# A change to a kernel

A Trainium2 kernel in raw Bass. Each change is traced through the code before it is run; then its result is given, and at the end why.

## The inputs

From the reference program:

~~~python
D_MODEL = 1024
BATCH = 1
SEQ = 512
DEPTH = 1
DEC_BATCH = 8
DEC_SEQ = 8
PAST_LEN = 1024
PAGE_SIZE = 128
HEAD_DIM = 64
ATTN_HEADS = 8
DILATED_GROUPS = ((128, 1), (512, 4), (2048, 16))
N_GROUPS = 3
ATTN_WIDTH = ATTN_HEADS * HEAD_DIM
RWKV_HEADS = 8
RWKV_WIDTH = RWKV_HEADS * HEAD_DIM
DECAY_LORA = 64
ICLR_LORA = 64
GATE_LORA = 128
D_FF = 2816
Q_BLOCK = 128
RMS_EPS = 1e-6
LN_X_EPS = 64e-5
ATTN_COLS = N_GROUPS * 3 * ATTN_WIDTH
SHIFT_SPLITS = (RWKV_WIDTH, 2 * RWKV_WIDTH, 3 * RWKV_WIDTH, 3 * RWKV_WIDTH + DECAY_LORA, 3 * RWKV_WIDTH + DECAY_LORA + ICLR_LORA)
SHIFT_COLS = 3 * RWKV_WIDTH + DECAY_LORA + ICLR_LORA + GATE_LORA
GATE_COLS = 2 * D_MODEL
IN_COLS = ATTN_COLS + SHIFT_COLS + GATE_COLS
kernel_name = 'hybrid_dilated_rwkv7_decoder_step'
~~~

The reference program's inputs, by name, type and shape:

~~~text
x_prompt: float32 [1, 512, 1024]
x_sample: float32 [8, 8, 1024]
cache_kv_w128: float32 [1, 8, 128, 2, 8, 64]
cache_kv_w512: float32 [1, 8, 512, 2, 8, 64]
cache_kv_w2048: float32 [1, 8, 1024, 2, 8, 64]
state_wkv: float32 [1, 8, 8, 64, 64]
state_shift: float32 [1, 8, 1792]
ffn1_norm: float32 [1, 1024]
ffn1_w_gate: float32 [1, 1024, 2816]
ffn1_w_up: float32 [1, 1024, 2816]
ffn1_w_down: float32 [1, 2816, 1024]
mix_norm: float32 [1, 1024]
w_in: float32 [1, 1024, 8448]
attn_q_norm: float32 [1, 3, 64]
attn_k_norm: float32 [1, 3, 64]
rwkv_mu: float32 [1, 1792]
rwkv_w0: float32 [1, 512]
rwkv_w_lora_up: float32 [1, 64, 512]
rwkv_a0: float32 [1, 512]
rwkv_a_lora_up: float32 [1, 64, 512]
rwkv_g_lora_up: float32 [1, 128, 512]
rwkv_k_k: float32 [1, 512]
rwkv_k_a: float32 [1, 512]
rwkv_r_k: float32 [1, 8, 64]
rwkv_ln_gain: float32 [1, 512]
rwkv_ln_bias: float32 [1, 512]
w_branch_attn: float32 [1, 512, 1024]
w_branch_rwkv: float32 [1, 512, 1024]
w_out: float32 [1, 1024, 1024]
ffn2_norm: float32 [1, 1024]
ffn2_w_gate: float32 [1, 1024, 2816]
ffn2_w_up: float32 [1, 1024, 2816]
ffn2_w_down: float32 [1, 2816, 1024]
~~~

## The kernel

This version passes the check below. Parts that the changes do not touch are left out, as marked.

~~~python
from contextlib import ExitStack
import numpy as np
import concourse.bass as bass
from concourse import mybir
F32 = mybir.dt.float32
F32R = mybir.dt.float32r
ALU = mybir.AluOpType
ACT = mybir.ActivationFunctionType
AX = mybir.AxisListType
D, FF = 1024, 2816
SEQ, DB, DS = 512, 8, 8
NS = DB * DS
# ... lines 13 to 18 left out
DH = 64
# ... lines 20 to 23 left out
C0 = float(np.exp(-0.5))
CH = 64
NCH = SEQ // CH
# ... lines 27 to 34 left out
_n = 0
for _name, _w in (("g1", 8), ("gm", 8), ("g2", 8), ("mu", 14), ("w0", 4), ("a0", 4), ("kk", 4), ("ka", 4), ("rk", 4),
                  ("lng", 4), ("lnb", 4), ("qg", 3), ("kg", 3), ("slp", 8), ("sls", 4), ("eps", 3), ("lnc", 4)):
    COLS[_name] = _n
    _n += _w
# ... lines 40 to 47 stand in the diff
NCONST = _n
CFIRST = 3 * 128
XL = KD // 2
PIECE = (15, 18, 16)
N_PIECE = 8 + 28 + 64
QKV_ORDER = ((0, 0), (0, 1), (1, 2), (2, 2), (1, 0), (1, 1), (2, 0), (2, 1), (0, 2))
WARM = 3
FILL = {"norm": 5, "tokens": (10, 1, 0, 0), "bonus": 0, "level": (1, 1, 1, 1, 0), "mv": 2, "xk": 2, "chunk": (1, 1, 1, 1, 1, 1, 1, 1)}
LEVELS = ("m4", "m8", "m16", "m32", "m64")
NMASK = 512 + NKEY
def constants():
    c = np.zeros((128, NCONST), np.float32)
# ... lines 60 to 65 stand in the diff
    put("ones", np.ones((128, 128)))
# ... lines 67 to 77 stand in the diff
    put("IU8", (t // DS == s // DS) & (t <= s))
    put("seq", (np.arange(64)[:, None] // DS == np.arange(8)[None, :]))
    reset = np.ones(NT)
    reset[0:SEQ:CH] = 0
    reset[SEQ::DS] = 0
    put("reset", np.broadcast_to(reset, (128, NT)))
    m = np.zeros((128, NMASK), np.float32)
    def negdist(dist, ok):
        return np.where(ok, -dist, NEG)
    res, sub = np.arange(128)[:, None] // 32, np.arange(128)[:, None] % 32
    key = np.arange(32)[None, :]
# ... lines 89 to 93 left out
    key = np.arange(128)[None, :]
# ... lines 95 to 97 left out
    row = np.arange(128)
    b, tt = (row // 16)[:, None], (row % 8)[:, None]
    o = 512
    for g in range(3):
# ... lines 102 to 104 left out
        kb, kt = (np.arange(64) // 8)[None, :], (np.arange(64) % 8)[None, :]
# ... lines 106 to 108 left out
def sample_positions(g):
    p = np.arange(PASTS[g])
# ... lines 111 to 113 left out
        self.eng, self.sem, self.base, self.k = eng, sem, 0, 0
# ... lines 115 to 129 left out
def build(nc, t):
    ctx = ExitStack()
    sems = {}
    def sem(name):
        if name not in sems:
            sems[name] = ctx.enter_context(nc.semaphore(name))
        return sems[name]
    def sb(c, name, shape, dt=F32):
        return c.enter_context(nc.sbuf_tensor(name, shape, dt))
    with ctx:
# ... lines 140 to 145 left out
        ps = ctx.enter_context(nc.psum_tensor("ps", [128, 8, 512], F32))
# ... lines 147 to 149 left out
        def K(name, rows=128):
            o, w = KCOL[name]
            return con[0:rows, o:o + w]
# ... lines 153 to 167 left out
        with ExitStack() as c:
            LR, LM, ZZ, XX, XT = ([sb(c, "%s%d" % (n, h), [128, 512]) for h in range(2)]
# ... lines 170 to 175 left out
            FM = sb(c, "fm", [128, 5, NT])
            KA, BH, KH, RH, UV = (FM[:, i] for i in range(5))
            TOK = sb(c, "tok", [128, 4, 4, 128])
            MV, W1 = sb(c, "mv", [128, 4, 128]), sb(c, "w1", [128, 4, 128])
            XK, UU = sb(c, "xk", [128, 512]), sb(c, "uu", [128, 4, 128])
            ST, XTK, GG = sb(c, "st", [128, NCH + 1, DH]), sb(c, "xtk", [128, 4, 128]), sb(c, "gg", [128, 2, 4, 128])
# ... lines 182 to 209 left out
        SLR, SLM, SZZ, SXX, SXT, SNK, SMK, SNB, SMV, SW1 = (a[0:64, :] for a in (
            LR[0], LM[0], ZZ[0], XX[0], XT[0], LM[1], ZZ[1], LR[1], XX[1], XT[1]))
        SUU = flat(W1)[0:64]
        TOS = [a[0:64, 0:512] for a in (CC, CX, EM, EP)]
        SPREAD = [[a[0:64, 0:512] for a in p] for p in ((UR, UK), (PR[0], PR[1]))]
        SXK, SU0 = XK[:, 0:256], SW[:, 0:256]
        SST = TOK[:, :, :, :].rearrange("p a t n -> p a (t n)")
# ... lines 217 to 227 left out
        def split_hi(act, P, par_, words):
# ... lines 229 to 231 left out
            nc.scalar.activation(w_hi[par_][:, 0:words], w_raw[par_][:, 0:words], ACT.Copy).then_inc(hi_done, 1)
# ... lines 233 to 248 left out
        def three_pass(par_, a_hi, a_lo, k0, nk, b, ready=None):
            for k in range(nk):
                if ready is not None and k >= ready[2]:
# ... lines 252 to 257 left out
        def keep_warm(bank, n):
            for _ in range(n):
                nc.tensor.matmul(ps[0:64, bank, 0:128], K("ident")[:, 0:64], K("ones"), start=True, stop=True)
# ... lines 261 to 290 left out
                last = nc.tensor.matmul(ps[:, 4 + c, 0:HC], K("ones"), SQ[m][q][:, c * HC:(c + 1) * HC], start=start, stop=stop)
            last.then_inc(sem("sq_summed"), 1)
        def units_and_squares(pe, m, P0, one):
# ... lines 294 to 296 left out
            with pe.Fori(1, 4) as j:
# ... lines 298 to 302 left out
        def splits_and_squares(act, m, P0, words):
# ... lines 304 to 309 left out
            with act.Fori(1, 3) as j:
# ... lines 311 to 321 left out
        def norm_act(act, own, m):
# ... lines 323 to 327 left out
            for k in range(KD):
                act.wait_ge(sem("hf_ready"), 8 * m + k + 1)
                nc.scalar.activation(h_hi[:, k, :], hf[k % 2][:, :], ACT.Copy).then_inc(sem("h_hi_ready"), 1)
# ... lines 331 to 350 left out
        def ffn_pe(pe, f, P0):
            def up(half, j0):
                with pe.Fori(j0, HALF) as j:
                    P = P0 + 15 * half + j
                    unit(pe, P, 0)
                    unit(pe, P, 1)
            def down(half):
                first = P0 + 15 * half + HALF
                done = HALF * (2 * f + half)
# ... lines 360 to 363 left out
                if (f, half) == (0, 1):
                    units_and_squares(pe, 1, first, one)
                else:
                    with pe.Fori(0, 4) as j:
# ... lines 368 to 375 left out
        def ffn_act(act, f, P0):
            def pair(P, j, words):
# ... lines 378 to 383 left out
                nc.scalar.activation(g_hi[:, j, :], gt[:, :], ACT.Copy).then_inc(sem("g_hi_ready"), 1)
                act.drain()
            def up(half):
                with act.Fori(0, HALF - 1) as j:
                    pair(P0 + 15 * half + j, j, W8)
                pair(P0 + 15 * half + HALF - 1, HALF - 1, W11)
            def down(half):
                first = P0 + 15 * half + HALF
                with act.Fori(1, 4) as j:
# ... lines 393 to 401 left out
            else:
                with act.Fori(0, 2) as half:
                    up(half)
                    down(half)
        def ffn_dve(dve, f, P0):
            with dve.Fori(0, 2) as half:
                with dve.Fori(0, HALF) as j:
                    P, G = P0 + 15 * half + j, HALF * (2 * f + half) + j
# ... lines 410 to 418 left out
                with dve.Fori(0, 4) as j:
                    P = P0 + 15 * half + HALF + j
                    for q in range(2):
                        dve.wait_ge(unit_done, 2 * P + q + 1)
                        dve.wait_ge(evac[q], P)
                        nc.vector.scalar_tensor_tensor(two(x[:, 2 * j + q, :]), bank2(2 * q), 0.5, two(x[:, 2 * j + q, :]),
                                                       ALU.mult, ALU.add).then_inc(evac[q], 1)
                        dve.drain()
        def ffn_pool(pool, P0):
            with pool.Fori(0, 2) as half:
                with pool.Fori(0, HALF) as j:
                    for q in range(2):
                        split_lo(pool, P0 + 15 * half + j, q, W8)
                with pool.Fori(0, 4) as j:
                    for q in range(2):
                        split_lo(pool, P0 + 15 * half + HALF + j, q, W11)
# ... lines 435 to 438 left out
        def ffn_sp(sp, P0, w8_0, w11_0):
            def some(half, j0, j1, down):
                def one(j):
                    for q in range(2):
                        if down:
                            load_unit(sp, P0 + 15 * half + HALF + j, q, t["w11"][w11_0 + 8 * half + 2 * j + q], W11)
                        else:
                            load_unit(sp, P0 + 15 * half + j, q, t["w8"][w8_0 + 22 * half + 2 * j + q], W8)
                    if down:
                        copy_cache(sp, 0 if P0 == 0 else 1, 4 * half + j)
                    else:
                        copy_cache(sp, 2, (-1 if P0 == 0 else 21) + 11 * half + j)
                with sp.Fori(j0, j1) as j:
# ... lines 452 to 459 left out
            else:
                with sp.Fori(0, 2) as half:
                    some(half, 0, HALF, False)
                    some(half, 0, 4, True)
# ... lines 464 to 473 left out
        def rows_of(h):
            return slice(64 * h, 64 * h + 64)
        def tile_of(a, T, h):
            return a[64 * h:64 * h + 64, T * 128:(T + 1) * 128]
        def rwkv_pe(pe):
# ... lines 479 to 485 stand in the diff
                        unit(pe, P, q)
                    filled = 0
                    def fill(slices):
                        nonlocal filled
                        for _ in range(slices):
                            P, q = gate_units((cc, c2))[filled // KD]
# ... lines 492 to 498 left out
                    pe.wait_ge(sem("lora_w%d" % c2), 16 * (cc + 1))
# ... lines 500 to 508 left out
                    for c in range(2):
                        last = nc.tensor.matmul(ps[:, 6 + c, 0:HC], K("bones"), TT[:, c * HC:(c + 1) * HC], start=True, stop=True)
                    last.then_inc(sem("kk_norm"), 1)
                    for a, arr, need in ((0, KA, 1), (1, BH, 2), (2, KH, 3), (3, UV, 4)):
# ... lines 513 to 516 left out
                        for T in range(4):
                            last = nc.tensor.transpose(ps[:, 4 + a, T * 128:(T + 1) * 128], arr[:, T * 128:(T + 1) * 128], K("ident"))
# ... lines 519 to 522 left out
                    for c in range(2):
                        last = nc.tensor.matmul(ps[:, 4 + c, 0:HC], K("bones"), TT[:, c * HC:(c + 1) * HC], start=True, stop=True)
# ... lines 525 to 538 left out
                    def read(n, h):
                        kind, a, d = counts[n]
                        if kind == "A":
                            pe.wait_ge(sem("mat_a%d" % h), N_A * ct + a)
                        else:
# ... lines 544 to 560 stand in the diff
                        for h in range(2):
                            bank_free(n, h)
                            if lv == 0:
                                pe.wait_ge(sem("inv_init%d" % h), ct + 1)
                            else:
                                read(n - 1, h)
                                pe.wait_ge(sem("lm_ready%d" % h), 4 * ct + lv)
                            product(n, h, cols(LM[h]), cols(XT[h]))
                        if lv < 4:
                            for h in range(2):
                                read(n, h)
                                bank_free(n + 1, h)
                                product(n + 1, h, cols(ZZ[h]), cols(XX[h]))
                            for h in range(2):
                                bank_free(n + 2, h)
                                product(n + 2, h, cols(XX[h]), cols(ZZ[h]))
                            n += 3
                        else:
                            for h in range(2):
                                read(n, h)
                                bank_free(n + 1, h)
                                product(n + 1, h, cols(XX[h]), cols(ZZ[h]))
                            n += 2
# ... lines 584 to 616 stand in the diff
                    for T in range(4):
                        for e in range(2):
                            tok = slice(64 * e, 64 * e + 64)
# ... lines 620 to 628 stand in the diff
                            for h in range(2):
                                o = ps[rows_of(h), IN_BANK[e], 64 * T:64 * T + 64]
                                nc.tensor.matmul(o, TOK[rows, 2, T, rows_of(h)], TOK[rows, 3, T, rows_of(h)], start=(T == 0),
                                                 stop=False, skip_group_check=True)
                                last = nc.tensor.matmul(o, TOK[rows, 1, T, rows_of(h)], W1[rows, T, rows_of(h)], start=False, stop=False,
# ... lines 634 to 637 left out
                    for ch in range(1, NCH):
                        e, T = ch % 2, ch // 2
                        pe.wait_ge(sem("st_ready"), 1 + NCH * ct + ch)
                        nc.tensor.matmul(ps[:, IN_BANK[e], 64 * T:64 * T + 64], GG[:, e, T, :], ST[:, ch, :], start=False, stop=True,
                                         skip_group_check=True).then_inc(sem("ds_done"), 1)
                        if ch == 1:
                            for h in range(2):
                                rows = rows_of(h)
                                for k in range(4):
                                    nc.tensor.matmul(ps[rows, 5, k * 128:(k + 1) * 128], TOK[:, 3, k, rows],
                                                     LM[h][:, k * 128:(k + 1) * 128], start=(k == 0), stop=False, skip_group_check=True)
                        for h in range(2):
# ... lines 650 to 662 stand in the diff
                        pe.wait_ge(sem("u_ready"), 2 * ct + h + 1)
                        for T in range(4):
                            last = nc.tensor.matmul(ps[rows, 5, T * 128:(T + 1) * 128], UU[:, T, rows], LR[h][:, T * 128:(T + 1) * 128],
                                                    start=False, stop=True, skip_group_check=True)
                    last.then_inc(sem("o_done"), 1)
        def rwkv_act(act, own):
            def take(P, q, n, e, tile):
# ... lines 670 to 672 left out
                nc.scalar.activation(two(PR[q][:, :]), bank2(2 * q), ACT.Copy).then_inc(evac[q], 1)
                act.drain()
                act.wait_ge(evac[q], P + 1)
                nc.scalar.activation(SH[:, tile, :], PR[q][:, SEQ - 1:NT:DS], ACT.Copy).then_inc(sem("shift_kept"), 1)
# ... lines 677 to 686 left out
            with act.Fori(0, 2) as cc:
                own.enter(cc, 2 * 4)
                for c2 in range(2):
                    ct = 2 * cc + c2
                    for P, q, n in rw_units((cc, c2)):
                        take(P, q, n, 2 + 6 * cc + 3 * c2 + n, 4 * n + ct)
                    def gate_out(n):
                        P, q = gate_units((cc, c2))[n]
# ... lines 695 to 697 left out
                        nc.scalar.activation(two(GS[q][:, :]), bank2(2 * q), ACT.Copy).then_inc(evac[q], 1)
# ... lines 699 to 707 left out
                    nc.scalar.activation(TT[:, :], KA, ACT.Square).then_inc(sem("kk_sq"), 1)
# ... lines 709 to 718 left out
                    for a in range(2):
                        act.wait_ge(sem("tr_done"), 4 * ct + a + 1)
                        nc.scalar.activation(TOK[:, a].rearrange("p t n -> p (t n)"), ps[:, 4 + a, :], ACT.Copy).then_inc(sem("tok_a"), 1)
                        act.drain()
                    gate_out(1)
                    act.wait_ge(sem("fm_ready"), 4 * ct + 4)
                    nc.scalar.activation(SV[:, ct], FM[:, :, SEQ:NT], ACT.Copy)
                    own(nc.scalar.activation(SVP[:, ct], EP[:, SEQ + DS - 1:NT:DS], ACT.Copy))
# ... lines 727 to 739 stand in the diff
                    act.drain()
                    act.wait_ge(sem("xtk_done"), ct + 1)
                    nc.scalar.activation(XTK[:, :, :].rearrange("p t n -> p (t n)"), ps[:, 5, :], ACT.Copy).then_inc(sem("xtk_evac"), 1)
                    act.drain()
# ... lines 744 to 749 stand in the diff
                    act.wait_ge(sem("o_done"), ct + 1)
                    nc.scalar.activation(o_rw[:, ct, 0:SEQ], ps[:, 5, :], ACT.Copy).then_inc(sem("o_evac"), 1)
                    act.drain()
                    gate_out(3)
# ... lines 754 to 759 left out
        def rwkv_dve(dve, own):
# ... lines 761 to 763 left out
            V.memset(ST[:, 0, :], 0.0).then_inc(sem("st_ready"), 1)
            dve.drain()
            dve.wait_ge(sem("rw_loaded"), 32)
            def mix(P, q, out, mu, tile):
# ... lines 768 to 774 left out
                V.scalar_tensor_tensor(out, out, mu, p[:, :], ALU.mult, ALU.add).then_inc(sem("mixed"), 1)
# ... lines 776 to 778 left out
            with dve.Fori(0, 2) as cc:
                own.enter(cc, RW_OWN)
                for c2 in range(2):
                    ct = 2 * cc + c2
                    for (P, q, n), out in zip(rw_units((cc, c2)), (UR[:, :], UK[:, :], UV)):
                        mix(P, q, out, P1("mu", 4 * n + ct), 4 * n + ct)
                    dve.wait_ge(sem("mixed"), 2 + 3 * (ct + 1))
                    V.tensor_scalar(KA, UK[:, :], P1("kk", ct), None, ALU.mult).then_inc(sem("kkr_ready"), 1)
                    dve.drain()
                    dve.wait_ge(sem("gates_ready"), ct + 1)
                    own(V.tensor_tensor_scan(CC[:, :], K("reset"), SW[:, :], 0.0, ALU.mult, ALU.add))
                    V.tensor_tensor(CX[:, :], CC[:, :], SW[:, :], ALU.subtract).then_inc(sem("cum_ready"), 1)
                    dve.drain()
                    own(V.tensor_scalar(BH, AA[:, :], 1.0, P1("ka", ct), ALU.subtract, ALU.mult))
                    own(V.scalar_tensor_tensor(UK[:, :], BH, 1.0, UK[:, :], ALU.add, ALU.mult))
                    rsqrt_dve(own, dve, RS_CT + ct + 1, bank2(6), SW[:, :], TT[:, :], 1)
                    own(V.scalar_tensor_tensor(TT[:, :], KA, back(1), SW[:, :], ALU.mult, ALU.mult))
                    dve.wait_ge(sem("exps_ready"), ct + 1)
                    V.tensor_tensor(KA, TT[:, :], CX[:, :], ALU.mult).then_inc(sem("fm_ready"), 1)
                    dve.drain()
                    own(V.tensor_tensor(TT[:, :], TT[:, :], AA[:, :], ALU.mult))
                    V.scalar_tensor_tensor(BH, TT[:, :], -1.0, EM[:, :], ALU.mult, ALU.mult).then_inc(sem("fm_ready"), 1)
                    dve.drain()
                    V.tensor_tensor(KH, UK[:, :], EM[:, :], ALU.mult).then_inc(sem("fm_ready"), 1)
# ... lines 803 to 807 left out
                    for a in range(2, 4):
                        dve.wait_ge(sem("tr_done"), 4 * ct + a + 1)
                        V.tensor_copy(TOK[:, a].rearrange("p t n -> p (t n)"), ps[:, 4 + a, :]).then_inc(sem("tok_d"), 1)
                        dve.drain()
                    dve.wait_ge(sem("bonus_sum"), ct + 1)
# ... lines 813 to 821 stand in the diff
                        dve.drain()
                        n_d[h] += 1
                    def my(h):
                        dve.wait_ge(sem("mat_d%d" % h), N_D * ct + n_d[h])
                    dve.wait_ge(sem("x_kept"), 16)
                    for h in range(2):
                        dve.wait_ge(sem("mat_done%d" % h), NPROD * ct + 2)
# ... lines 829 to 837 stand in the diff
                    for lv in range(5):
                        n = 2 + 3 * lv
                        if lv < 4:
                            for h in range(2):
                                dve.wait_ge(sem("mat_done%d" % h), NPROD * ct + n + 1)
                                V.tensor_tensor(by_tile(LM[h][:, :]), by_tile(LR[h][:, :]), mask(LEVELS[lv + 1]), ALU.mult)\
                                    .then_inc(sem("lm_ready%d" % h), 1)
                                dve.drain()
                            for h in range(2):
                                dve.wait_ge(sem("mat_done%d" % h), NPROD * ct + n + 3)
                                if lv == 0:
# ... lines 849 to 869 stand in the diff
                        ins = V.tensor_tensor(GG[rows, :, :, rows], ps[rows, 5:7, :].rearrange("p e (t n) -> p e t n", n=128)[:, :, :, rows],
                                              K("id2")[rows].unsqueeze(1).unsqueeze(1).to_broadcast([64, 2, 4, DH]), ALU.add)
                    ins.then_inc(sem("gg_evac"), 1)
                    dve.drain()
                    dve.wait_ge(sem("inflow_done"), ct + 1)
                    for ch in range(NCH):
                        e, T = ch % 2, ch // 2
                        if ch:
                            dve.wait_ge(sem("ds_done"), (NCH - 1) * ct + ch)
                        V.tensor_scalar(ST[:, ch + 1, :], ps[:, IN_BANK[e], 64 * T:64 * T + 64], EP[:, 64 * ch + 63:64 * ch + 64], None,
# ... lines 880 to 882 left out
                    for h in range(2):
                        dve.wait_ge(sem("u_done"), 2 * ct + h + 1)
                        V.tensor_tensor(UU[:, :, rows_of(h)], ps[:, 6 + h, 0:256].rearrange("p (t n) -> p t n", n=DH),
                                        W1[:, :, rows_of(h)], ALU.add).then_inc(sem("u_ready"), 1)
# ... lines 887 to 894 left out
        def rwsam_pe(pe):
            def heads(bank, lhs, rhs, where=mc):
                for ct, h in HEADS:
                    last = nc.tensor.matmul(ps[0:64, bank, where(ct, h)], lhs(ct, h), rhs(ct, h), start=True, stop=True)
                last.then_inc(sem("smat"), 1)
            def scores(bank, a, b):
                for ct, h in HEADS:
                    last = nc.tensor.matmul(ps[0:64, bank + h, 64 * ct:64 * ct + 64], SV[rows_of(h), ct, a, :], SV[rows_of(h), ct, b, :],
# ... lines 903 to 908 left out
            for i, a in enumerate((0, 1, 2, 4)):
                for ct in range(CT):
                    last = nc.tensor.transpose(ps[0:64, 4 + i, 128 * ct:128 * ct + 128], SV[:, ct, a, :], K("ident"))
# ... lines 912 to 931 left out
            for ct, h in HEADS:
                last = nc.tensor.matmul(ps[rows_of(h), 5, 64 * ct:64 * ct + 64], TOS[0][:, hc(ct, h)], SXT[:, mc(ct, h)],
# ... lines 934 to 939 left out
            for ct, h in HEADS:
                for b in range(DB):
                    c = slice(64 * ct + 8 * b, 64 * ct + 8 * b + 8)
                    last = nc.tensor.matmul(ps[rows_of(h), 6, c], SST[rows_of(h), ct, 64 * b:64 * b + 64], SXK[rows_of(h), c],
# ... lines 944 to 946 left out
            for ct in range(CT):
                last = nc.tensor.transpose(ps[0:64, 7, 128 * ct:128 * ct + 128], SU0[:, 64 * ct:64 * ct + 64], K("ident"))
            last.then_inc(sem("smat"), 1)
            pe.wait_ge(sem("s_dve"), 6)
            for h in range(2):
                for ct in range(CT):
                    o = ps[rows_of(h), 4, 64 * ct:64 * ct + 64]
                    nc.tensor.matmul(o, SUU[:, hc(ct, h)], SNB[:, mc(ct, h)], start=(ct == 0), stop=False, skip_group_check=True)
                    nc.tensor.matmul(o, TOS[3][:, hc(ct, h)], SNK[:, mc(ct, h)], start=False, stop=True, skip_group_check=True)
                    for b in range(DB):
                        c = slice(64 * ct + 8 * b, 64 * ct + 8 * b + 8)
                        last = nc.tensor.matmul(ps[rows_of(h), 0, c], SST[rows_of(h), ct, 64 * b:64 * b + 64],
                                                SV[rows_of(h), ct, 3, 8 * b:8 * b + 8], start=True, stop=True)
            last.then_inc(sem("smat"), 1)
            for ct, h in HEADS:
# ... lines 962 to 964 left out
                o = ps[rows_of(h), 5 + ct % 2, :]
                nc.tensor.matmul(o, TOS[1][:, hc(ct, h)], SPREAD[h][0], start=True, stop=False)
                nc.tensor.matmul(o, TOS[2][:, hc(ct, h)], SPREAD[h][1], start=False, stop=True).then_inc(sem("s_dstate"), 1)
        def rwsam_act(act, own):
            def take(need, out, src):
                act.wait_ge(sem("smat"), need)
                nc.scalar.activation(out, src, ACT.Copy).then_inc(sem("s_act"), 1)
                act.drain()
            nc.scalar.preload_act_table_set("natural_log_exp_and_others")
            for i in range(2):
                act.wait_ge(sem("s_tr"), i + 1)
                nc.scalar.activation(TOS[i], ps[0:64, 4 + i, :], ACT.Copy).then_inc(sem("s_tok_a"), 1)
# ... lines 977 to 984 left out
            nc.scalar.activation(o_rw[:, :, SEQ:NT], ps[:, 4, 0:256].rearrange("p (c n) -> p c n", c=CT), ACT.Copy)\
# ... lines 986 to 990 left out
        def rwsam_dve(dve, own):
# ... lines 992 to 994 left out
            def mask(name):
                return K(name, 64)[:, 0:64].unsqueeze(1).to_broadcast([64, 8, 64])
# ... lines 997 to 1000 left out
            def mask4(name):
                return K(name, 64)[:, 0:64].unsqueeze(1).unsqueeze(1).to_broadcast([64, 2, CT, 64])
# ... lines 1003 to 1007 left out
            own(V.tensor_tensor(by_pair(SXT), score_banks(2), mask4("m2T"), ALU.mult))
            dve.wait_ge(sem("s_act"), 1)
            own(V.tensor_tensor(by_head(SXX), by_head(SLR), mask("m2"), ALU.mult))
            V.tensor_tensor(by_head(SXX), by_head(SXX), mask("ident"), ALU.add)
            V.tensor_tensor(by_head(SXT), by_head(SXT), mask("ident"), ALU.add)
            V.tensor_tensor(by_head(SLM), by_head(SLR), mask("m4"), ALU.mult).then_inc(sem("s_inv"), 1)
# ... lines 1014 to 1016 left out
            V.tensor_tensor(SXX, SXX, ps[0:64, 7, :], ALU.add)
            V.tensor_tensor(SXT, SXT, ps[0:64, 4, :], ALU.add)
            V.tensor_tensor(by_head(SLM), by_head(SLR), mask("m8"), ALU.mult).then_inc(sem("s_inv"), 1)
# ... lines 1020 to 1022 left out
            V.tensor_tensor(SXT, SXT, ps[0:64, 7, :], ALU.add).then_inc(sem("s_dve"), 1)
            dve.drain()
            for i, (out, m) in enumerate(((SMK, "SU8"), (SNB, "IU8"), (SNK, "IU8"))):
# ... lines 1026 to 1033 left out
            V.tensor_tensor(SUU, SW1, ps[0:64, 7, :], ALU.add).then_inc(sem("s_dve"), 1)
# ... lines 1035 to 1039 left out
            V.tensor_tensor(o_rw[:, :, SEQ:NT], o_rw[:, :, SEQ:NT], ps[:, 0, 0:256].rearrange("p (c n) -> p c n", c=CT), ALU.add)\
                .then_inc(sem("o_sample"), 1)
            dve.drain()
            seq = K("seq", 64).unsqueeze(2).to_broadcast([64, 8, 64])
            for ct in range(CT):
                for h in range(2):
                    if ct:
                        dve.wait_ge(sem("s_dstate"), 2 * ct + h - 1)
                    for a, src in ((0, SUU), (1, TOS[3])):
                        ins = V.tensor_tensor(by_head(SPREAD[h][a]), src[:, hc(ct, h)].unsqueeze(1).to_broadcast([64, 8, 64]),
# ... lines 1050 to 1055 left out
        def new_state(dve, own, ct):
# ... lines 1057 to 1060 left out
            V.tensor_tensor(s3, s3, SVP[:, ct, :].unsqueeze(2).to_broadcast([128, DB, DH]), ALU.mult).then_inc(sem("s_new"), 1)
# ... lines 1062 to 1071 left out
                    last = nc.tensor.matmul(ps[:, 4 + c, 0:HC], K("bones"), o_rw[:, ct, c * HC:(c + 1) * HC], start=True, stop=True)
# ... lines 1073 to 1078 left out
                    last = nc.tensor.matmul(ps[:, 6 + c, 0:HC], K("bones"), FS[ct % 2][:, c * HC:(c + 1) * HC], start=True, stop=True)
# ... lines 1080 to 1162 left out
                                last = nc.tensor.matmul(ps[:, 4 + c, 0:HC], K("bones"), asq[:, c * HC:(c + 1) * HC],
                                                        start=True, stop=True)
# ... lines 1165 to 1177 left out
                                nc.tensor.transpose(ps[:, 6, 128 * T:128 * T + 128], QKV[:, 0, 2, 128 * T:128 * T + 128], K("ident"))
                            for j in range(3):
                                last = nc.tensor.transpose(ps[0:64, 7, 128 * j:128 * j + 128], QKV[:, j, 2, SEQ:NT], K("ident"))
# ... lines 1181 to 1238 left out
                                last = nc.tensor.transpose(ps[:, TBANK[h], 128 * i:128 * i + 128], a, K("ident"))
# ... lines 1240 to 1275 left out
                            last = nc.tensor.transpose(ps[0:w, TBANK[tl % 2], 128 * i:128 * i + 128], SB[:, c:c + w], K("ident"))
# ... lines 1277 to 1280 left out
                        last = nc.tensor.transpose(ps[:, OUT_T, 128 * n:128 * n + 128], ON[:, n, :], K("ident"))
# ... lines 1282 to 1302 left out
                        last = nc.tensor.transpose(ps[:, SOUT_T, 128 * e:128 * e + 128], OS[:, 128 * e:128 * e + 128], K("ident"))
                    last.then_inc(sem("os_tr"), 1)
        def att_act(act):
            own = Drained(act)
            nc.scalar.preload_act_table_set("natural_log_exp_and_others")
            with act.Fori(0, 2) as cc:
                for c2 in range(2):
# ... lines 1310 to 1314 left out
                    for P, q, n in at_units(cc, c2):
# ... lines 1316 to 1321 left out
                        nc.scalar.activation(two(QKV[:, g, kind, :]), bank2(2 * q), ACT.Copy).then_inc(evac[q], 1)
# ... lines 1323 to 1327 left out
                    act.wait_ge(evac[us_last(cc, c2)[1]], us_last(cc, c2)[0] + 1)
# ... lines 1329 to 1340 left out
                    for n in range(4):
# ... lines 1342 to 1347 left out
                        nc.scalar.activation(PT[0][:, 0:m, :].rearrange("p k n -> p (k n)"), ps[:, TBANK[0], 0:128 * m],
                                             ACT.Copy).then_inc(sem("pt_copied0"), 1)
# ... lines 1350 to 1492 left out
        def merge_act(act):
            for k in range(8):
                src = o_at[:, k, :] if k < 4 else o_rw[:, k - 4, :]
                nc.scalar.activation(o_hi[:, k, :], src, ACT.Copy).then_inc(sem("o_hi_ready"), 1)
                act.drain()
            with act.Fori(0, 4) as jj:
                for q in range(2):
# ... lines 1500 to 1506 left out
                    nc.scalar.activation(m_hi[:, j, :], mA[:, :], ACT.Copy).then_inc(sem("m_hi_ready"), 1)
                    act.drain()
            splits_and_squares(act, 2, P_OUT, W8)
        def merge_dve(dve, own):
# ... lines 1511 to 1516 left out
            with dve.Fori(0, 4) as jj:
                own.enter(jj, 2)
                for q in range(2):
# ... lines 1520 to 1527 left out
                    V.tensor_tensor(mA[:, :], mA[:, :], sR[:, :], ALU.add).then_inc(sem("mrg_ready"), 1)
# ... lines 1529 to 1535 left out
            with dve.Fori(0, 4) as jj:
                for q in range(2):
                    P = P_OUT + jj
                    dve.wait_ge(unit_done, 2 * P + q + 1)
                    V.tensor_tensor(two(x[:, 2 * jj + q, :]), two(x[:, 2 * jj + q, :]), bank2(2 * q), ALU.add).then_inc(evac[q], 1)
# ... lines 1541 to 1628 left out
        def _(sp):
# ... lines 1630 to 1641 left out
            with sp.Fori(0, 2) as cc:
                sp.wait_ge(sem("lora_done"), 1 + 4 * cc)
                for c2 in range(2):
                    sp.dma_start(LO[c2][:, :], t["lora"][2 * cc + c2]).then_inc(sem("lora_w%d" % c2), 16)
# ... lines 1646 to 1697 left out
def kernel(**inputs):
# ... lines 1699 to 1712 left out
    for ct in range(CT):
# ... lines 1714 to 1722 left out
    def cols(v, n):
        return v.reshape(n, 128).T
# ... lines 1725 to 1770 left out
~~~

## The check

Each version is built for the chip and then run in the instruction-level simulator with its race detector on. The run must end, and the outputs must be finite and agree with the reference within bounds. A version can fail by a data race, a semaphore race, a deadlock, NaN or inf, wrong values, a read of memory that it has not written, or a refusal by the build. The simulator fills memory that was never written with NaN and refuses most reads of bytes that still belong to an earlier tile.

## Change 1, to the kernel above

~~~diff
--- before.py
+++ after.py
@@ -40,8 +40,8 @@
 NPAR = _n
 KCOL = {}
 _n = 0
-for _name, _w in (("ident", 128), ("ones", 128), ("bones", 128), ("m2T", 128), ("m2", 128), ("m4", 128), ("m8", 128),
-                  ("m16", 128), ("m32", 128), ("m64", 128), ("SU", 128), ("IU", 128), ("SU8", 64), ("IU8", 64),
+for _name, _w in (("ident", 128), ("ones", 128), ("bones", 128), ("m2T", 64), ("m2", 64), ("m4", 64), ("m8", 64),
+                  ("m16", 64), ("m32", 64), ("m64", 64), ("SU", 64), ("IU", 128), ("SU8", 64), ("IU8", 64),
                   ("seq", 8), ("id2", 64), ("reset", NT)):
     KCOL[_name] = (_n, _w)
     _n += _w
@@ -60,6 +60,8 @@
     def put(name, a):
         o, w = KCOL[name]
         c[:a.shape[0], o:o + w] = a
+    def both(m):
+        return np.concatenate([m[:64, :64], m[64:, 64:]])
     r = np.arange(128)
     t, s = r[:, None], r[None, :]
     put("ident", np.eye(128))
@@ -67,11 +69,11 @@
     put("bones", (t // 64 == s // 64))
     for b in (2, 4, 8, 16, 32, 64):
         m = (t // b == s // b) & (t % b >= b // 2) & (s % b < b // 2)
-        put("m%d" % b, m)
+        put("m%d" % b, both(m))
         if b == 2:
-            put("m2T", m.T)
+            put("m2T", both(m.T))
     put("id2", (t % 64 == s[:, :64]))
-    put("SU", (t // CH == s // CH) & (t < s))
+    put("SU", both((t // CH == s // CH) & (t < s)))
     put("IU", (t // CH == s // CH) & (t <= s))
     t, s = t[:64], s[:, :64]
     put("SU8", (t // DS == s // DS) & (t < s))
@@ -479,7 +481,7 @@
             unit(pe, P_RW, 0, ready=("h_ready", 8, 0))
             unit(pe, P_RW, 1)
             pe.wait_ge(sem("lora_in_ready"), 2)
-            with pe.Fori(0, 2) as cc:
+            for cc in range(2):
                 for c2 in range(2):
                     ct = 2 * cc + c2
                     for P, q, n in rw_units((cc, c2)):
@@ -544,17 +546,25 @@
                             pe.wait_ge(sem("mat_d%d" % h), N_D * ct + d)
                     def product(n, h, lhs, rhs):
                         for T in range(4):
-                            last = nc.tensor.matmul(ps[:, 4 + (2 * n + h) % 4, T * 128:(T + 1) * 128], lhs(T), rhs(T),
-                                                    start=True, stop=True)
+                            for e in range(2):
+                                last = nc.tensor.matmul(ps[rows_of(e), 4 + (2 * n + h) % 4, 64 * T:64 * T + 64], lhs(T, e), rhs(T, e),
+                                                        start=True, stop=True)
                         last.then_inc(sem("mat_done%d" % h), 1)
+                    def whole_product(n, h, lhs, rhs):
+                        for T in range(4):
+                            last = nc.tensor.matmul(ps[:, 4 + (2 * n + h) % 4, T * 128:(T + 1) * 128], tile_of(lhs, T, h),
+                                                    tile_of(rhs, T, h), start=True, stop=True)
+                        last.then_inc(sem("mat_done%d" % h), 1)
+                    def of_chunk(a, h):
+                        return lambda T, e: a[rows_of(h), 64 * (2 * T + e):64 * (2 * T + e) + 64]
                     def cols(a):
-                        return lambda T: a[:, T * 128:(T + 1) * 128]
+                        return lambda T, e: a[rows_of(e), 64 * T:64 * T + 64]
                     for h in range(2):
                         bank_free(0, h)
-                        product(0, h, lambda T: tile_of(KA, T, h), lambda T: tile_of(BH, T, h))
+                        product(0, h, of_chunk(KA, h), of_chunk(BH, h))
                     for h in range(2):
                         bank_free(1, h)
-                        product(1, h, lambda T: tile_of(BH, T, h), lambda T: tile_of(KA, T, h))
+                        product(1, h, of_chunk(BH, h), of_chunk(KA, h))
                     n = 2
                     for lv in range(5):
                         fill(FILL["level"][lv])
@@ -584,33 +594,35 @@
                     for lhs, rhs in ((KH, KA), (BH, RH), (KH, RH)):
                         for h in range(2):
                             bank_free(n, h)
-                            product(n, h, lambda T: tile_of(lhs, T, h), lambda T: tile_of(rhs, T, h))
+                            if lhs is KH and rhs is KA:
+                                product(n, h, of_chunk(lhs, h), of_chunk(rhs, h))
+                            else:
+                                whole_product(n, h, lhs, rhs)
                         n += 1
                     assert n == NPROD
                     for h in range(2):
                         read(NPROD - 3, h)
                         read(NPROD - 2, h)
                         for T in range(4):
-                            last = nc.tensor.matmul(ps[:, 6, T * 128 + 64 * h:T * 128 + 64 * h + 64], ZZ[h][:, T * 128:(T + 1) * 128],
-                                                    TOK[:, 3, T, 64 * h:64 * h + 64], start=True, stop=True)
+                            for e in range(2):
+                                last = nc.tensor.matmul(ps[rows_of(e), 6, T * 128 + 64 * h:T * 128 + 64 * h + 64],
+                                                        cols(ZZ[h])(T, e), TOK[rows_of(e), 3, T, rows_of(h)], start=True, stop=True)
                     last.then_inc(sem("mv_done"), 1)
                     for h in range(2):
                         read(NPROD - 1, h)
-                        for T in range(4):
-                            last = nc.tensor.matmul(ps[64 * h:64 * h + 64, 4, T * 128:(T + 1) * 128], TOK[:, 0, T, 64 * h:64 * h + 64],
-                                                    XT[h][:, T * 128:(T + 1) * 128], start=True, stop=True)
-                    last.then_inc(sem("xk_done"), 1)
                     for h in range(2):
                         for T in range(4):
-                            last = nc.tensor.matmul(ps[:, 5, T * 128 + 64 * h:T * 128 + 64 * h + 64], XT[h][:, T * 128:(T + 1) * 128],
-                                                    TOK[:, 0, T, 64 * h:64 * h + 64], start=True, stop=True)
+                            for e in range(2):
+                                last = nc.tensor.matmul(ps[rows_of(e), 5, T * 128 + 64 * h:T * 128 + 64 * h + 64],
+                                                        cols(XT[h])(T, e), TOK[rows_of(e), 0, T, rows_of(h)], start=True, stop=True)
                     last.then_inc(sem("xtk_done"), 1)
                     fill(FILL["mv"])
                     pe.wait_ge(sem("mv_evac"), ct + 1)
                     for h in range(2):
                         for T in range(4):
-                            last = nc.tensor.matmul(ps[:, 7, T * 128 + 64 * h:T * 128 + 64 * h + 64], XT[h][:, T * 128:(T + 1) * 128],
-                                                    MV[:, T, 64 * h:64 * h + 64], start=True, stop=True)
+                            for e in range(2):
+                                last = nc.tensor.matmul(ps[rows_of(e), 7, T * 128 + 64 * h:T * 128 + 64 * h + 64],
+                                                        cols(XT[h])(T, e), MV[rows_of(e), T, rows_of(h)], start=True, stop=True)
                     last.then_inc(sem("w1_done"), 1)
                     fill(FILL["xk"])
                     pe.wait_ge(sem("xtk_evac"), ct + 1)
@@ -620,9 +632,7 @@
                             last = nc.tensor.matmul(ps[:, 5 + e, 128 * T:128 * T + 128], XTK[tok, T, :], TOK[tok, 1, T, :],
                                                     start=True, stop=True)
                     last.then_inc(sem("gg_done"), 1)
-                    pe.wait_ge(sem("xk_evac"), ct + 1)
                     pe.wait_ge(sem("w1_evac"), ct + 1)
-                    nc.tensor.matmul(ps[:, 4, 0:8], K("ident"), W1[:, 0, 0:8], start=True, stop=True)
                     for e in range(2):
                         rows = rows_of(e)
                         for T in range(4):
@@ -650,13 +660,23 @@
                             rows = rows_of(h)
                             nc.tensor.matmul(ps[rows, 5, ch * 64:ch * 64 + 64], ST[rows, ch, :], RH[rows, ch * 64:ch * 64 + 64],
                                              start=False, stop=False, skip_group_check=True)
+                        if ch in (1, 3):
+                            half = ch // 2
+                            if half:
+                                pe.wait_ge(sem("xk_evac"), 2 * ct + 1)
+                            for k in range(4):
+                                for h in range(2):
+                                    last = nc.tensor.matmul(ps[rows_of(h), 6, 64 * k:64 * k + 64], TOK[rows_of(half), 0, k, rows_of(h)],
+                                                            XT[h][rows_of(half), 64 * k:64 * k + 64], start=True, stop=True)
+                            last.then_inc(sem("xk_done"), 1)
                         fill(FILL["chunk"][ch])
                     assert filled == 4 * KD
+                    pe.wait_ge(sem("xk_evac"), 2 * ct + 2)
                     for h in range(2):
                         for ch in range(NCH):
                             e, T = ch % 2, ch // 2
                             last = nc.tensor.matmul(ps[64 * e:64 * e + 64, 6 + h, 64 * T:64 * T + 64],
-                                                    XK[rows_of(h), 64 * ch:64 * ch + 64], ST[rows_of(h), ch, :], start=True, stop=True)
+                                                    XK[rows_of(h), 256 * e + 64 * T:256 * e + 64 * T + 64], ST[rows_of(h), ch, :], start=True, stop=True)
                         last.then_inc(sem("u_done"), 1)
                     for h in range(2):
                         rows = rows_of(h)
@@ -727,13 +747,13 @@
                     act.wait_ge(sem("x_kept"), 16)
                     for h in range(2):
                         act.wait_ge(sem("mat_done%d" % h), NPROD * ct + 1)
-                        nc.scalar.activation(LR[h][:, :], ps[:, 4 + h, :], ACT.Copy).then_inc(sem("mat_a%d" % h), 1)
+                        nc.scalar.activation(LR[h][:, 0:256], ps[:, 4 + h, 0:256], ACT.Copy).then_inc(sem("mat_a%d" % h), 1)
                         act.drain()
                     for lv in range(5):
                         n = 2 + 3 * lv
                         for h in range(2):
                             act.wait_ge(sem("mat_done%d" % h), NPROD * ct + n + 1)
-                            nc.scalar.activation(ZZ[h][:, :], ps[:, 4 + (2 * n + h) % 4, :], ACT.Copy).then_inc(sem("mat_a%d" % h), 1)
+                            nc.scalar.activation(ZZ[h][:, 0:256], ps[:, 4 + (2 * n + h) % 4, 0:256], ACT.Copy).then_inc(sem("mat_a%d" % h), 1)
                             act.drain()
                     act.wait_ge(sem("mv_done"), ct + 1)
                     nc.scalar.activation(MV[:, :, :].rearrange("p t n -> p (t n)"), ps[:, 6, :], ACT.Copy).then_inc(sem("mv_evac"), 1)
@@ -744,6 +764,10 @@
                     act.wait_ge(sem("w1_done"), ct + 1)
                     nc.scalar.activation(W1[:, :, :].rearrange("p t n -> p (t n)"), ps[:, 7, :], ACT.Copy).then_inc(sem("w1_evac"), 1)
                     act.drain()
+                    for half in range(2):
+                        act.wait_ge(sem("xk_done"), 2 * ct + half + 1)
+                        nc.scalar.activation(XK[:, 256 * half:256 * half + 256], ps[:, 6, 0:256], ACT.Copy).then_inc(sem("xk_evac"), 1)
+                        act.drain()
                     gate_out(2)
                     act.wait_ge(sem("st_ready"), 1 + NCH * ct + NCH)
                     act.dma_start(t["wkv_p"][ct], ST[:, NCH, :]).then_inc(sem("wkvp_stored"), 16)
@@ -813,9 +837,9 @@
                     V.tensor_tensor(two(BN[:, ct]), bank2(4), two(UV), ALU.mult).then_inc(sem("bonus_evac"), 1)
                     dve.drain()
                     def by_tile(a):
-                        return a.rearrange("p (t n) -> p t n", t=4)
+                        return a[:, 0:256].rearrange("p (t n) -> p t n", t=4)
                     def mask(name):
-                        return K(name).unsqueeze(1).to_broadcast([128, 4, 128])
+                        return K(name).unsqueeze(1).to_broadcast([128, 4, 64])
                     n_d = [0, 0]
                     def evac_d(h, ins):
                         ins.then_inc(sem("mat_d%d" % h), 1)
@@ -829,9 +853,9 @@
                         evac_d(h, V.tensor_tensor(by_tile(XT[h][:, :]), by_tile(ps[:, 6 + h, :]), mask("m2T"), ALU.mult))
                         dve.wait_ge(sem("mat_a%d" % h), N_A * ct + 1)
                         own(V.tensor_tensor(by_tile(XX[h][:, :]), by_tile(LR[h][:, :]), mask("m2"), ALU.mult))
-                        V.tensor_tensor(by_tile(XX[h][:, :]), by_tile(XX[h][:, :]), mask("ident"), ALU.add)
+                        V.tensor_tensor(by_tile(XX[h][:, :]), by_tile(XX[h][:, :]), mask("id2"), ALU.add)
                         my(h)
-                        V.tensor_tensor(by_tile(XT[h][:, :]), by_tile(XT[h][:, :]), mask("ident"), ALU.add)
+                        V.tensor_tensor(by_tile(XT[h][:, :]), by_tile(XT[h][:, :]), mask("id2"), ALU.add)
                         V.tensor_tensor(by_tile(LM[h][:, :]), by_tile(LR[h][:, :]), mask(LEVELS[0]), ALU.mult)\
                             .then_inc(sem("inv_init%d" % h), 1)
                         dve.drain()
@@ -849,21 +873,23 @@
                                     dve.wait_ge(sem("inv_init%d" % h), ct + 1)
                                 else:
                                     my(h)
-                                evac_d(h, V.tensor_tensor(XX[h][:, :], XX[h][:, :], ps[:, 4 + (2 * n + 2 + h) % 4, :], ALU.add))
-                                evac_d(h, V.tensor_tensor(XT[h][:, :], XT[h][:, :], ps[:, 4 + (2 * n + 4 + h) % 4, :], ALU.add))
+                                evac_d(h, V.tensor_tensor(XX[h][:, 0:256], XX[h][:, 0:256], ps[:, 4 + (2 * n + 2 + h) % 4, 0:256], ALU.add))
+                                evac_d(h, V.tensor_tensor(XT[h][:, 0:256], XT[h][:, 0:256], ps[:, 4 + (2 * n + 4 + h) % 4, 0:256], ALU.add))
                         else:
                             for h in range(2):
                                 dve.wait_ge(sem("mat_done%d" % h), NPROD * ct + n + 2)
                                 my(h)
-                                evac_d(h, V.tensor_tensor(XT[h][:, :], XT[h][:, :], ps[:, 4 + (2 * n + 2 + h) % 4, :], ALU.add))
+                                evac_d(h, V.tensor_tensor(XT[h][:, 0:256], XT[h][:, 0:256], ps[:, 4 + (2 * n + 2 + h) % 4, 0:256], ALU.add))
                     for n, out, m in ((NPROD - 3, ZZ, "SU"), (NPROD - 2, LR, "IU"), (NPROD - 1, LM, "IU")):
                         for h in range(2):
                             dve.wait_ge(sem("mat_done%d" % h), NPROD * ct + n + 1)
-                            evac_d(h, V.tensor_tensor(by_tile(out[h][:, :]), by_tile(ps[:, 4 + (2 * n + h) % 4, :]), mask(m), ALU.mult))
+                            a, b = out[h][:, :], ps[:, 4 + (2 * n + h) % 4, :]
+                            if m == "SU":
+                                evac_d(h, V.tensor_tensor(by_tile(a), by_tile(b), mask(m), ALU.mult))
+                            else:
+                                a, b = (v.rearrange("p (t n) -> p t n", t=4) for v in (a, b))
+                                evac_d(h, V.tensor_tensor(a, b, K(m).unsqueeze(1).to_broadcast([128, 4, 128]), ALU.mult))
                     assert n_d == [N_D, N_D]
-                    dve.wait_ge(sem("xk_done"), ct + 1)
-                    V.tensor_copy(XK[:, :], ps[:, 4, :]).then_inc(sem("xk_evac"), 1)
-                    dve.drain()
                     dve.wait_ge(sem("gg_done"), ct + 1)
                     for h in range(2):
                         rows = rows_of(h)
~~~

### Trace

1. Hunks in order.
- `KCOL`: m2T to m64 and SU shrink to 64 columns; IU stays 128.
- `both` stacks the two diagonal 64x64 blocks; it is used for the m masks and SU.
- `rwkv_pe`: `pe.Fori(0, 2)` becomes a Python `range(2)`.
- `product` writes 64x64 blocks to banks 4 to 7; `whole_product`, `of_chunk` and a new `cols` appear.
- Tail products: KH·KA is compact, the last two stay whole. mv (bank 6), xtk (bank 5) and w1 (bank 7) go blockwise. The xk block in bank 4 is removed.
- The wait on `xk_evac` and the dummy matmul into bank 4 are removed.
- xk now goes to bank 6 at ch 1 and ch 3; u reads `XK` in a new order.
- ACT copies 256 columns of LR and ZZ and evacuates XK twice.
- DVE: 256-column `by_tile`, 64-wide masks, `id2` for `ident`; its XK copy is removed.

2. Constants. Does every reader of a narrowed mask take 64 columns? `mask` broadcasts to [128, 4, 64] for m2T, m2, id2, LEVELS and SU, all now 64 wide. IU is read through its own [128, 4, 128] broadcast. The sample phase uses `K(name, 64)[:,0:64]`, and rows 0:64 of `both(m)` are the old top-left block. `id2` is `t % 64 == s[:, :64]`, an identity in each half. `CFIRST = 3 * 128` covers ident, ones and bones, which did not move. SU is put before `t, s` are cut to 64. Closed.

3. Python loop. Body expressions such as `16 * (cc + 1)` and `N_D * ct + d` take integers. `unit(pe, P_RW, 0, ...)` already passes an integer P. `fill` keeps its `nonlocal filled`, set per ct. The fills sum to 5+11+0+4+2+2+8 = 32, which matches `4 * KD` with KD 8. Closed for the printed lines.

4. Block algebra. For n=0, `of_chunk(KA, h)(T, e)` takes rows of head h and columns 64(2T+e), contraction 64, with output at rows 64e and columns 64T. T=0,e=0 is chunk 0; T=3,e=1 is chunk 7 at columns 448:512. That is the diagonal block of the old 128x128 product; every old cross block was masked to zero. In the levels, `cols(a)` takes rows 64e and columns 64T, so contraction stays inside one chunk. Products of block-diagonal matrices keep those blocks, so the result is the same.

5. Coverage of compact data. LR gets 0:256 from ACT, XT from bank 6+h (n=1: 4+(2+h)%4), XX from LR, LM by `by_tile`, and ZZ by ACT. Each reader takes 0:256. The final `out` for LR and LM is 512 wide from `whole_product`, and the later readers `LM[h][:, k * 128:(k + 1) * 128]` and LR need 512: all written, cross blocks zeroed by IU. ZZ from SU is compact, read by `cols(ZZ[h])`. No unwritten column is read in the printed lines. The sample phase writes SXT and SXX whole through its masked multiplies.

6. Could two row tiles meet in one PSUM bank and quadrant? The Trainium skill's PSUM page says different row tiles of TensorE may not write one bank at once. With `of_chunk` the row tile is h and the bank differs per h. With `cols`, mv, xtk and w1 the row tile is e and the output quadrants are those of e: different quadrants. Every such matmul has start and stop, so bit clearing harms no open group. Closed for these.

7. Banks in the tail. NPROD = 2+12+2+3 = 19. n=16 uses banks 4/5, n=17 6/7, n=18 4/5. mv into bank 6 follows `read(NPROD - 2, h)`, so n=17 is evacuated. xtk into bank 5 follows both `read(NPROD - 1, h)`, whose loop remains though it now holds only the wait. w1 into bank 7 also follows n=17's evacuation. gg into 5 and 6 follows `xtk_evac` and `mv_evac`.

8. Removed wait and dummy. Which banks does the inflow use? `IN_BANK` is left out. Banks 0:3 serve the units; 5 and 6 hold gg, for which no printed wait precedes the inflow. That points to 4 and 7. u's write into bank 7 waits only for state 7, while state 8 is read from `IN_BANK[1]`, so 7 for e=0 and 4 for e=1 fits the printed order. Bank 4's last occupant is now n=18, h=0, evacuated before `read(18, 0)` passes; bank 7's is w1, covered by `w1_evac`. The dummy fed nothing: the inflow's own `start=(T == 0)` clears bits per h quadrants, and later T overwrite. Its removal is harmless.

9. New xk into bank 6 at ch 1. Is gg evacuated? PE has waited `st_ready` >= 1+8ct+1, which DVE raises only after its gg evacuation, `dve.drain()` and `inflow_done`. So bank 6 is free. Half 0: row tile 0, column tiles h, columns 0:256. ACT waits `xk_done` >= 2ct+1, copies to XK[:,0:256], and raises `xk_evac` to 2ct+1. PE at ch 3 waits that value before row tile 64 writes the same bank. ACT then reaches 2ct+2, which PE awaits before u h=0 writes bank 6. For ct=3 the values are 7 and 8. Each wait is met by one ordered increment stream from one engine.

10. Indices. `TOK[rows_of(half), 0, k, rows_of(h)]` is chunk 2k+half, head h; `XT[h][rows_of(half), 64 * k:...]` is that chunk's block. XK column 256*half+64k is read by u as 256e+64T with e=ch%2, T=ch//2. Correct. XK reuse: ACT's next write follows an `xk_done` that PE raises after the previous u matmuls, and matmuls complete in program order per the Trainium skill's TensorE page. XT and TOK are rewritten only after later PE increments.

11. Deadlock through ACT? ACT now waits for `xk_done` at ch 3 before `gate_out(2)`. PE between w1 and ch 3 needs `xtk_evac`, `w1_evac` and the first `xk_evac`, which ACT raises before it waits for the second `xk_done`, `st_ready` (DVE, which waits on gg, inflow and ds, not on ACT there) and fill slices. Slices before the chunks are 24, so the chunk fills are exactly gate unit 3. Unit 3 would hang if its weight split sat in `gate_out(2)`. Lines 695-697 and 699-707 are left out, so this is not settled by print. In `ffn_act`, `pair(..., W8)` runs HALF-1 times and the last call takes W11, so an evacuation there splits the next P of the same q; by that pattern unit 3's split belongs with unit 1, in `gate_out(1)`, already past. The accumulator bank for unit 3 likewise is freed by `gate_out(1)`. No cycle appears in the printed lines.

12. Counts. `n_d` per head: n=1 one, eight in levels 0 to 3, one in level 4, three in the tail, unchanged. `mat_a` increments are unchanged. The removed XK copy used `xk_evac`, not `own`, so `RW_OWN` holds; ACT's new copies likewise leave its own count of 8.

13. Legality. ACT reads PSUM and writes SBUF for XK, 256 columns on 128 partitions; matmul operands start at partitions 0 or 64. The DVE inputs start at partition 0.

14. Weighing. No certain fault was found. The riskiest new access is xk half 1 into bank 6, closed by `pe.wait_ge(sem("xk_evac"), 2 * ct + 1)`. The residual risk is the delayed `gate_out(2)`, whose hidden lines could close a cycle. The forecast is a pass.

Verdict before the run: it passes the check (chance of passing: 85 in 100).

### Result

The version passed the check. It also gave the right result on a Trainium2 chip.

## Why change 1 passed

A near version failed with a data race:

~~~text
PsumBankConflict: PSUM bank conflict (core 0): DVE READ(ps) and the earlier PE WRITE(ps) both use PSUM bank 5, partitions 0-31, and nothing orders them: the earlier instruction is PE instruction #3895 and engine DVE is only synchronized with PE instructions through #3872.
Prior Instruction I-1683 :  PE Matmult out=[dt.float32@ps_set+2944:[[4096, 64], [1, 64]]] in=[dt.float32@tok_set+384:[[2048, 64], [1, 64]], dt.float32@xt0_set+192:[[512, 64], [1, 64]]] start_tensor_calc=True stop_tensor_calc=True tile_size=(64, 64) tile_position=(0, 0) 
[cut]
~~~

From that version to this one:

~~~diff
--- before.py
+++ after.py
@@ -611,4 +611,5 @@
                     for h in range(2):
                         read(NPROD - 1, h)
+                    for h in range(2):
                         for T in range(4):
                             for e in range(2):
~~~

The easiest place to break was the reuse of PSUM bank 5 by the xtk product. Product n = 18 (`NPROD - 1`) uses bank 4 for h = 0 and bank 5 for h = 1. xtk writes bank 5 for both heads. It may start only when DVE has read head 1's product out of bank 5.

The line that keeps this is the second `for h in range(2):`. The first loop now holds only `read(NPROD - 1, h)`, so both waits pass before any xtk matmul.

The near version lacks that line. PE waited for head 0's evacuation of bank 4, then wrote bank 5. The message's PE write fits: `ps_set+2944` is 5·512 + 384, hence bank 5, T = 3, h = 0, with `xt0_set+192` as T = 3. It names the DVE access only as a read of bank 5, partitions 0-31. Likely that is the masked copy into `LM[1]`.

The rule is in the message and in the Trainium skill's PSUM page: two engines on one bank and quadrant must be ordered. That page says the hardware raises an error rather than stalling; no run of the near version on a chip is shown.

In the kernel before the change, the removed xk block, writing bank 4, shared the loop with the reads, and xtk already had its own loop.

The trace in hindsight. The forecast was right. Step 7 decided it: it put n = 18 in banks 4/5 and noted that xtk follows both `read(NPROD - 1, h)` waits in a loop that "now holds only the wait". The near version fails at that very place. 

Step 8 guessed the banks of `IN_BANK`, which is left out. Step 11 guessed from `ffn_act` where unit 3's weight split sits, since the lines of `gate_out` are left out. The pass settles step 11's doubt that the later `gate_out(2)` closes a cycle; it does not print the values of `IN_BANK`.

To carry over. When a block is removed from a loop that also holds per-head waits, check that all the waits still come before the next write to a bank that another head's product occupies.
